# A change to a kernel

A Trainium2 kernel in raw Bass. Each change is traced through the code before it is run; then its result is given, and at the end why.

## The inputs

From the reference program:

~~~python
D_MODEL = 1024
BATCH = 1
SEQ = 256
DEPTH = 2
HEAD_DIM = 64
SWA_HEADS = 6
SWA_KV_HEADS = 2
SWA_WINDOW = 128
SWA_BLOCK = 128
SSD_HEADS = 6
SSD_HEAD_DIM = 64
SSD_D_INNER = SSD_HEADS * SSD_HEAD_DIM
SSD_GROUPS = 2
SSD_STATE = 64
SSD_CONV = 5
SSD_CHUNK = 128
DIFF_HEADS = 4
DIFF_QK_DIM = 32
DIFF_V_DIM = 2 * DIFF_QK_DIM
DIFF_Q_BLOCK = 128
N_ALIBI_HEADS = SWA_HEADS + DIFF_HEADS
A_Q_DIM = SWA_HEADS * HEAD_DIM
A_KV_DIM = SWA_KV_HEADS * HEAD_DIM
SSD_BC_DIM = SSD_GROUPS * SSD_STATE
SSD_CONV_DIM = SSD_D_INNER + 2 * SSD_BC_DIM
SSD_DT_DIM = 2 * SSD_HEADS
DIFF_QK_WIDTH = DIFF_HEADS * 2 * DIFF_QK_DIM
DIFF_V_WIDTH = DIFF_HEADS * DIFF_V_DIM
D_IN = A_Q_DIM + 2 * A_KV_DIM + SSD_D_INNER + SSD_CONV_DIM + SSD_DT_DIM + 2 * DIFF_QK_WIDTH + DIFF_V_WIDTH
D_MIX = A_Q_DIM + SSD_D_INNER + DIFF_V_WIDTH
N_EXPERT_GROUPS = 4
EXPERTS_PER_GROUP = 8
N_EXPERTS = N_EXPERT_GROUPS * EXPERTS_PER_GROUP
EXPERT_TOP_K = 2
D_FF_EXPERT = 512
NORM_EPS = 1e-6
~~~

The reference program's inputs, by name, type and shape:

~~~text
x: float32 [1, 256, 1024]
attn_norm_w: float32 [2, 1024]
w_in: float32 [2, 1024, 2444]
swa_sink: float32 [2, 6]
ssd_conv_w: float32 [2, 5, 640]
ssd_conv_b: float32 [2, 640]
ssd_dt_bias: float32 [2, 2, 6]
ssd_a_log: float32 [2, 2, 6]
ssd_d: float32 [2, 6]
ssd_norm_w: float32 [2, 384]
diff_lambda: float32 [2, 4, 32]
diff_subln_w: float32 [2, 64]
w_out: float32 [2, 1024, 1024]
ffn_norm_w: float32 [2, 1024]
w_router_group: float32 [2, 1024, 4]
b_router_group: float32 [2, 4]
w_router_expert: float32 [2, 1024, 32]
b_router_expert: float32 [2, 32]
w_gate: float32 [2, 32, 1024, 512]
w_up: float32 [2, 32, 1024, 512]
w_down: float32 [2, 32, 512, 1024]
final_norm_w: float32 [1024]
~~~

## The kernel

This version passes the check below. Parts that the changes do not touch are left out, as marked.

~~~python
import math
from contextlib import ExitStack
import concourse.bass as bass
from concourse import mybir
ALU = mybir.AluOpType
ACT = mybir.ActivationFunctionType
AX_X = mybir.AxisListType.X
F32 = mybir.dt.float32
BF16 = mybir.dt.bfloat16
I32 = mybir.dt.int32
P = 128
DEPTH, SEQ, D = 2, 256, 1024
TT = SEQ // P
KC = D // P
EPS = 1e-6
NEG = -1e30
A_H, A_KV, A_D = 6, 2, 64
REP = A_H // A_KV
WINDOW = 128
S_H, S_P, S_N, S_G, TAPS = 6, 64, 64, 2, 5
# ... lines 21 to 43 left out
PW = 512
NG, EPG = 4, 8
NE = NG * EPG
FF = 512
FC = FF // P
# ... lines 49 to 55 stand in the diff
K_AN, K_FN, K_CW, K_CB = 0, KC, 2 * KC, 2 * KC + CC * TAPS
NCOL = K_CB + CC
R_SN = 0
R_SL = R_SN + S_IN
# ... lines 60 to 67 left out
def mixer_steps():
# ... lines 69 to 74 left out
    s += [("cum",), ("xs", 0), ("xs", 1), ("cb", 0), ("cb", 1), ("xdt",)]
    s += [("row", 0, 0), ("row", 0, 1), ("sc", 0), ("vz", 0), ("sc", 1), ("nm", 0), ("row", 1, 0), ("y", 0)]
    s += [("row", 1, 1), ("sc", 2), ("nm", 1), ("vz", 1), ("row", 2, 0), ("y", 1)]
    s += [("zs", 0), ("zs", 1), ("ck", 0), ("pT", 0), ("row", 2, 1), ("ck", 1), ("pT", 1)]
    s += [("sc", 3), ("nm", 2), ("row", 3, 0), ("y", 2), ("cv",), ("oa", 0), ("pT", 2)]
    s += [("sc", 4), ("nm", 3), ("row", 3, 1), ("pT", 3), ("oa", 1)]
    s += [("sc", 5), ("nm", 4), ("row", 4, 0), ("y", 3), ("pT", 4), ("sc", 6), ("nm", 5), ("row", 4, 1), ("pT", 5), ("oa", 2)]
    s += [("sc", 7), ("row", 5, 0), ("y", 4), ("sc", 8), ("nm", 6), ("row", 5, 1), ("pT", 6), ("sc", 9), ("y", 5), ("od", 0)]
    s += [("ybn",), ("sc", 10), ("nm", 7), ("pT", 7), ("sc", 11), ("od", 1), ("yT", 0), ("yT", 1)]
# ... lines 84 to 96 stand in the diff
    return step[0] in ("xT", "xbc", "fT")
def on(engine, step):
    if engine == "pe":
        return step[0] in ON_PE
    if shared(step):
        return (step[1] % 2 == 0) == (engine == "act")
    return step[0] in (ON_DVE if engine == "dve" else ON_ACT)
# ... lines 104 to 109 left out
BANKS = 8
PE_STEPS = list(COUNT["pe"])
BANK = {}
for _s in PE_STEPS:
    BANK[_s] = len(BANK) % BANKS
# ... lines 115 to 126 stand in the diff
            return ctx.enter_context(nc.semaphore(name))
        base = [-(-nc.sbuf_base // 64) * 64]
        def sb(name, shape, dt=F32, at=None):
            size = math.prod(shape[1:]) * (2 if dt == BF16 else 4)
            here = at[0] if at is not None else base[0]
            t = nc.alloc_sbuf_tensor_at(name, shape, dt, offset=here)
            (at if at is not None else base)[0] = here + -(-size // 64) * 64
            return t
        x = sb("x", [P, TT, D])
        ring = [sb(f"ring{i}", [P, KC * FF]) for i in range(6)]
# ... lines 137 to 140 left out
        ident = sb("ident", [P, P])
        identb = sb("identb", [P, P], BF16)
        upto = sb("upto", [P, P])
        since = sb("since", [P, P])
        before = sb("before", [P, P])
        ones = sb("ones", [P, P])
        smask = sb("smask", [P, 2, P], BF16)
        dist = sb("dist", [P, TT * P + P])
# ... lines 149 to 157 stand in the diff
        q = [arena]
        xdt = sb("xdt", [P, 2, TT, S_IN], at=q)
        pbuf2 = sb("pbuf2", [P, TT, SEQ], at=q)
        hT = sb("hT", [P, KC, SEQ], at=m)
# ... lines 162 to 185 left out
        cum = sb("cum", [P, TT, 3, 2 * S_H], at=m)
# ... lines 187 to 193 left out
        m2 = [arena]
        xh = sb("xh", [P, TT, D], at=m2)
        hT2 = sb("hT2", [P, KC, SEQ], at=m2)
        st2 = sb("st2", [P, 8], at=m2)
        fnw = sb("fnw", [P, KC], at=m2)
        lgt = sb("lgt", [P, TT, NG + NE], at=m2)
        ga = sb("ga", [P, 4, TT, NG], at=m2)
        gs = sb("gs", [P, 12, TT], at=m2)
        em = sb("em", [P, 2, TT, NE], at=m2)
        ta = sb("ta", [P, TT, NE], at=m2)
        oh = sb("oh", [P, 2, TT, NE], at=m2)
# ... lines 205 to 217 stand in the diff
        actv = sb("actv", [P, GQ], at=m2)
        actT = sb("actT", [P, P], at=m2)
        ysb = sb("ysb", [P, D], at=m2)
        m3 = [m2[0]]
        fw = sb("fw", [P, D], at=m3)
        fin = sb("fin", [P, TT, D], at=m3)
        assert max(m[0], m2[0], m3[0]) <= nc.sbuf_usable_end, (m[0], m2[0], m3[0], nc.sbuf_usable_end)
        ps = [ctx.enter_context(nc.psum_tensor(f"ps{i}", [P, 512], F32)) for i in range(BANKS)]
# ... lines 226 to 231 stand in the diff
        names = ("prep_ready", "prep_mm", "prep_copied", "gate_mm", "up_mm", "exp_ready", "act_ready", "actT_mm",
# ... lines 233 to 255 stand in the diff
            x_v = x_in.rearrange("o (t p) d -> p (o t) d", p=P)
            sp_.dma_start(x[:, :, :], x_v).then_inc(x_loaded, 16)
            gate_v = w_gate.rearrange("l e (p k) f -> (l e) p (k f)", k=KC)
            up_v = w_up.rearrange("l e (p k) f -> (l e) p (k f)", k=KC)
            down_v = w_down.rearrange("l e (c p) d -> (l e) p c d", p=P)
            def load_matrix(i, ge, at, signal):
                if i < 2:
                    src = (gate_v, up_v)[i][bass.ds(ge, 1), :, :].rearrange("o p n -> p (o n)")
                    sp_.dma_start(at[:, :], src).then_inc(signal, 16)
                else:
# ... lines 266 to 274 stand in the diff
                        sp_.wait_ge(done["pe"], nth(li, "pe", LAST_USE[n - 2]))
                        sp_.sem_inc(waits_passed, 1)
                    src, (c0, w) = ((w_in, W_IN_PIECES[n]) if n < len(W_IN_PIECES)
                                    else (w_out, W_OUT_PIECES[n - len(W_IN_PIECES)]))
                    s, _ = piece_slot(n)
                    v = src[bass.ds(li, 1), :, c0:c0 + w].rearrange("o (k p) n -> p (o k) n", p=P)
                    sp_.dma_start(wm[s][:, :, 0:w], v).then_inc(piece_ready[s], 16)
                sp_.wait_ge(done["pe"], 1 + li * len(COUNT["pe"]))
# ... lines 283 to 288 stand in the diff
                              ).then_inc(params_ready, 16)
                sp_.dma_start(wr[:, :, :], w_router[bass.ds(li, 1), :, :].rearrange("o (p k) n -> p (o k) n", k=KC)
# ... lines 291 to 318 stand in the diff
            out_v = out.rearrange("o (t p) d -> p (o t) d", p=P)
            for t in range(TT):
                sp_.wait_ge(final_dve, t + 2)
                sp_.dma_start(out_v[:, t, :], fin[:, t, :]).then_inc(stored, 16)
            sp_.wait_ge(stored, 16 * TT)
        @block.gpsimd
        def _(pool):
            g = nc.gpsimd
            n = [0]
            def put(ins):
                n[0] += 1
# ... lines 330 to 335 stand in the diff
            for t in (upto, since, before, ones):
                put(g.memset(t[:, :], 1.0))
            put(g.memset(smask[:, :, :], 0.0))
            put(g.memset(prior[:, :], 0.0))
            put(g.iota(dist[:, :], pattern=[[-1, TT * P + P]], base=P, channel_multiplier=1,
                       allow_small_or_imprecise_dtypes=True))
# ... lines 342 to 351 stand in the diff
            back = [[-1, P]]
            put(g.affine_select(out=ident[:, :], in_=ident[:, :], compare_op=ALU.not_equal, fill=1.0, base=0,
                                pattern=back, channel_multiplier=1))
            put(g.affine_select(out=upto[:, :], in_=upto[:, :], compare_op=ALU.is_ge, fill=0.0, base=0,
                                pattern=row, channel_multiplier=-1))
            put(g.affine_select(out=since[:, :], in_=since[:, :], compare_op=ALU.is_ge, fill=0.0, base=0,
                                pattern=back, channel_multiplier=1))
            put(g.affine_select(out=before[:, :], in_=before[:, :], compare_op=ALU.is_ge, fill=0.0, base=-1,
                                pattern=row, channel_multiplier=-1))
            put(g.affine_select(out=smask[:, 0, :], in_=smask[:, 0, :], compare_op=ALU.is_ge, fill=NEG, base=0,
                                pattern=row, channel_multiplier=-1))
            put(g.affine_select(out=smask[:, 1, :], in_=smask[:, 1, :], compare_op=ALU.is_ge, fill=NEG, base=0,
                                pattern=back, channel_multiplier=1))
# ... lines 365 to 368 left out
            put(g.affine_select(out=distw[:, :], in_=distw[:, :], compare_op=ALU.is_ge, fill=0.0, base=P,
                                pattern=wide, channel_multiplier=1))
            put(g.affine_select(out=dist[:, :], in_=dist[:, :], compare_op=ALU.is_ge, fill=0.0, base=-P,
                                pattern=ediw, channel_multiplier=-1))
# ... lines 373 to 375 left out
            put(g.affine_select(out=distw[:, :], in_=dist[:, :], compare_op=ALU.is_ge, fill=NEG, base=P + WINDOW,
                                pattern=wide, channel_multiplier=1))
            sync()
            put(g.affine_select(out=distw[:, :], in_=distw[:, :], compare_op=ALU.is_ge, fill=NEG, base=WINDOW - P,
                                pattern=ediw, channel_multiplier=-1))
            assert n[0] == NCONST
        @block.tensor
# ... lines 383 to 406 stand in the diff
                pe.wait_ge(S["act_ready"], 1 + n)
                tr(b_up[:, P:2 * P], actv[:, :], ident[:, :]).then_inc(S["actT_mm"], 1)
            def down(S, w, n):
                pe.wait_ge(S["y_copied_act"], n)
                pe.wait_ge(S["y_copied_dve"], n)
                wv = w[:, :].rearrange("p (c d) -> p c d", c=FC)
                for c in range(FC):
                    for j in range(NQ):
# ... lines 415 to 424 stand in the diff
                def piece(n):
                    s, uses = piece_slot(n)
                    pe.wait_ge(piece_ready[s], (li * uses + n // 2 + 1) * 16)
                    return wm[s]
                for s in STEPS:
                    if not on("pe", s):
                        continue
# ... lines 432 to 438 stand in the diff
                        if s[1] == 0:
                            pe.wait_ge(done["act"], nth(li, "act", ("xn",)))
                            pe.wait_ge(done["dve"], nth(li, "dve", ("xn",)))
                        for t in range(TT):
                            last = tr(bank[:, t * P:(t + 1) * P], xn[:, t, s[1] * P:(s[1] + 1) * P], ident[:, :])
                    elif kind in ("xbc", "cq", "aq", "ak", "ck"):
                        if s == ("xbc", 0):
                            w = piece(0)
                            pe.wait_ge(done["act"], nth(li, "act", ("xT", KC - 2)))
                            pe.wait_ge(done["dve"], nth(li, "dve", ("xT", KC - 1)))
# ... lines 449 to 503 left out
                    elif kind == "row":
                        _, h, d = s
                        tri = (upto, since)[d]
                        c = d * S_H + h
                        pe.wait_ge(done["dve"], nth(li, "dve", ("cum",)))
# ... lines 509 to 537 left out
                    elif kind == "pT":
                        h = s[1]
                        pe.wait_ge(done["dve"], nth(li, "dve", ("nm", h)))
                        pb = pbuf[(h if h < A_H else A_H + 2 * (h - A_H)) % 3]
# ... lines 542 to 570 left out
                    elif kind == "out":
                        _, t, half = s
                        w = piece(5 + half)
                        pe.wait_ge(done["act"], nth(li, "act", ("cT",)))
# ... lines 575 to 588 left out
                    elif kind == "lg":
                        pe.wait_ge(done["act"], nth(li, "act", ("fT", KC // 2 - 2)))
                        pe.wait_ge(done["dve"], nth(li, "dve", ("fT", KC // 2 - 1)))
                        pe.wait_ge(params_ready, (li + 1) * 48)
                        n = NG + NE
                        for t in range(TT):
                            for k in range(KC):
                                last = mm(bank[:, t * n:(t + 1) * n], hT2[:, k, t * P:(t + 1) * P], wr[:, k, :],
                                          start=(k == 0), stop=(k == KC - 1))
                    elif kind == "rank":
                        pe.wait_ge(done["dve"], nth(li, "dve", ("route",)))
                        mm(bank[:, 0:NE], before[:, :], sel[:, 0, :], start=True, stop=True)
                        mm(bank[:, NE:2 * NE], ones[:, :], sel[:, 0, :], start=True, stop=False)
# ... lines 602 to 622 stand in the diff
                        pe.wait_ge(M["prep_copied"], 1 + 3 * g)
                        for u in range(NQ):
                            r = 3 * (u % 2)
# ... lines 626 to 665 stand in the diff
            act.wait_ge(x_loaded, 16)
            act.wait_ge(consts_ready, NCONST)
            def act_exp(S, n):
                act.wait_ge(S["gate_mm"], 1 + n)
                A(eg[:, :], b_gate[:, 0:GQ], ACT.Exp, scale=-1.0).then_inc(S["exp_ready"], 1)
# ... lines 671 to 680 stand in the diff
                act.sem_inc(waits_passed, 1)
                for s in STEPS:
                    if not on("act", s):
                        continue
                    kind = s[0]
                    bank = ps[BANK[s]] if s in BANK else None
# ... lines 687 to 742 left out
                    elif kind == "row":
                        _, h, d = s
                        c = d * S_H + h
                        act.wait_ge(done["dve"], nth(li, "dve", ("cum",)))
# ... lines 747 to 753 left out
                    elif kind == "sc":
                        u = s[1]
                        act.wait_ge(done["dve"], nth(li, "dve", ("sc", u)))
                        pb = pbuf[u % 3]
# ... lines 758 to 781 left out
                    elif kind == "cT":
                        last = A(mixT[:, 2 * REP:MC, :].rearrange("p c t -> p (c t)"), bank[:, :], ACT.Copy)
                    elif kind == "fT":
                        for a in range(2):
                            k = 2 * s[1] + a
                            last = A(hT2[:, k, :], bank[:, a * SEQ:(a + 1) * SEQ], ACT.Copy, scale=colp[:, K_FN + k:K_FN + k + 1])
                    elif kind == "route":
                        act.wait_ge(done["dve"], nth(li, "dve", ("lg",)))
# ... lines 790 to 812 stand in the diff
            act.drain()
            act.wait_ge(sums_read_dve, 1 + DEPTH)
            A(xh[:, 1, :], x[:, 1, :], ACT.Square, accum_out=st2[:, 1:2]).then_inc(final_act, 1)
        @block.vector
        def _(dve):
            v = nc.vector
            dve.wait_ge(consts_ready, NCONST)
# ... lines 820 to 836 left out
            def prep(g):
                four = [P, TT, NQ, SLOTS]
                one_hot, weighted = (p[:, :, :].rearrange("p t (e s) -> p t e s", e=NQ) for p in (Pb, Pw))
                v.tensor_tensor(one_hot, iota[:, 0:SLOTS].unsqueeze(1).unsqueeze(1).broadcast_to(four),
                                R[:, :, bass.ds(g * NQ, NQ)].unsqueeze(3).broadcast_to(four), ALU.is_equal)
                dve.drain()
                v.tensor_tensor(weighted, one_hot, W[:, :, bass.ds(g * NQ, NQ)].unsqueeze(3).broadcast_to(four), ALU.mult
                                ).then_inc(M["prep_ready"], 1)
# ... lines 845 to 852 stand in the diff
                dve.drain()
                dve.wait_ge(S["exp_ready"], 1 + n)
                v.tensor_scalar(sg[:, :], eg[:, :], 1.0, None, ALU.add)
                dve.drain()
                v.reciprocal(eg[:, :], sg[:, :])
                dve.drain()
                v.tensor_tensor(gu[:, :], eg[:, :], b_gate[:, 0:GQ], ALU.mult)
# ... lines 860 to 878 stand in the diff
                dve.sem_inc(waits_passed, 1)
                for s in STEPS:
                    if not on("dve", s):
                        continue
                    kind = s[0]
                    bank = ps[BANK[s]] if s in BANK else None
# ... lines 885 to 887 left out
                    if kind in ("sq", "sq2"):
# ... lines 889 to 892 left out
                        dve.sem_inc(waits_passed, 1)
# ... lines 894 to 992 left out
                    elif kind == "row":
                        dve.wait_ge(done["act"], nth(li, "act", s))
                        _, h, d = s
# ... lines 996 to 1011 left out
                    elif kind == "sc":
# ... lines 1013 to 1019 left out
                        pb = pbuf[u % 3]
# ... lines 1021 to 1035 left out
                    elif kind == "nm":
                        h = s[1]
                        if h < A_H:
                            u = h
                            dve.wait_ge(done["act"], nth(li, "act", ("sc", u)))
# ... lines 1041 to 1046 left out
                        else:
                            u = A_H + 2 * (h - A_H)
                            dve.wait_ge(done["act"], nth(li, "act", ("sc", u + 1)))
# ... lines 1050 to 1083 left out
                    elif kind == "out":
                        _, t, half = s
# ... lines 1086 to 1129 left out
                    elif kind == "route":
                        dve.wait_ge(done["act"], nth(li, "act", ("route",)))
# ... lines 1132 to 1139 left out
                        v.tensor_tensor(ta[:, :, :], oh[:, 1, :, :], gs[:, 9, :].unsqueeze(2).broadcast_to([P, TT, NE]), ALU.mult)
                        dve.drain()
                        v.tensor_tensor(em[:, 0, :, :], oh[:, 0, :, :], gs[:, 8, :].unsqueeze(2).broadcast_to([P, TT, NE]), ALU.mult)
                        dve.drain()
                        v.tensor_tensor(W[:, :, 0:NE], em[:, 0, :, :], ta[:, :, :], ALU.add)
                        dve.drain()
                        last = v.tensor_tensor(sel[:, :, :], oh[:, 0, :, :], oh[:, 1, :, :], ALU.add)
                    elif kind == "rank":
# ... lines 1148 to 1182 stand in the diff
                            e = li * NE + (turn * 2 + b) * NQ + u + 1
                            if u == 0:
# ... lines 1185 to 1205 stand in the diff
            dve.wait_ge(sums_read_act, 1 + DEPTH)
            dve.drain()
            v.scalar_tensor_tensor(xh[:, 0, :], x[:, 0, :], 1.0, x[:, 0, :], ALU.mult, ALU.mult, accum_out=st2[:, 0:1])
            dve.wait_ge(final_act, 1)
            rsqrt(st2, TT, 1.0 / D).then_inc(final_dve, 1)
# ... lines 1211 to 1244 left out
~~~

## The check

Each version is built for the chip and then run in the instruction-level simulator with its race detector on. The run must end, and the outputs must be finite and agree with the reference within bounds. A version can fail by a data race, a semaphore race, a deadlock, NaN or inf, wrong values, a read of memory that it has not written, or a refusal by the build. The simulator fills memory that was never written with NaN and refuses most reads of bytes that still belong to an earlier tile. The race detector takes semaphore waits and drains, with what follows from them, as order. Queue order serves between TensorE's matmuls and transposes, except in the row-tile case below; on another engine it does not order a compute instruction's write after an earlier compute instruction's read, whatever the distance. It also counts as data races, when nothing orders them, two engines on one PSUM bank and 32-partition quadrant, reads included; two matmuls from different row tiles of one tiling mode into one bank and quadrant; and two Pool instructions in which different Q7 cores both read or both write the same 16 partitions, the cores being counted from each operand's start partition. A wait on an engine's compute instruction covers its earlier compute instructions. Most reads of SBUF or PSUM bytes last written under another tensor's name are refused, padding included.

## Change 1, to the kernel above

~~~diff
--- before.py
+++ after.py
@@ -49,7 +49,7 @@
 SLOTS = 32
 NQ = P // SLOTS
 GQ, DQ = FF // NQ, D // NQ
-EXTRA = 16
+MORE = SEQ // SLOTS - 1
 HALF = KC // 2
 BATCHES = NE // NQ
 TURNS = BATCHES // 2
@@ -84,13 +84,13 @@
     s += [("sc", 12), ("nm", 8), ("pT", 8), ("sc", 13), ("od", 2), ("nm", 9), ("pT", 9), ("od", 3), ("ycn",), ("cT",)]
     s += [("out", t, h) for t in range(TT) for h in range(2)]
     s += [("sq2",), ("xn2",)] + [("fT", j) for j in range(KC // 2)]
-    s += [("lg",), ("route",), ("acc",), ("rank",), ("ov1",), ("ov2",)]
+    s += [("lg",), ("route",), ("acc",), ("rank",), ("ov",)]
     return s
 STEPS = mixer_steps()
 ON_PE = {"xT", "xbc", "dt", "cq", "aq", "ak", "cum", "xs", "cb", "row", "sc", "y", "vz", "pT", "ck", "cv", "oa", "od",
-         "yT", "cT", "out", "acc", "fT", "lg", "rank", "ov1", "ov2"}
+         "yT", "cT", "out", "acc", "fT", "lg", "rank", "ov"}
 ON_DVE = {"sq", "xn", "par", "lam", "dt", "dta", "conv", "silu", "cum", "xdt", "row", "sc", "nm", "y", "zs", "ybn", "ycn", "out", "sq2",
-          "lg", "route", "rank", "ov1", "ov2"}
+          "lg", "route", "rank", "ov"}
 ON_ACT = {"sq", "xn", "par", "lam", "dta", "silu", "row", "sc", "vz", "zs", "pT", "ck", "cv", "oa", "od", "yT", "cT", "cq",
           "aq", "ak", "xs", "cb", "sq2", "xn2", "route"}
 def shared(step):
@@ -115,12 +115,12 @@
 BANK[("acc",)] = 0
 for _j in range(KC // 2):
     BANK[("fT", _j)] = 4 + _j
-for _j, _n in enumerate(("lg", "rank", "ov1", "ov2")):
+for _j, _n in enumerate(("lg", "rank", "ov")):
     BANK[(_n,)] = 4 + _j
 def reader(step):
     if shared(step):
         return "act" if step[1] % 2 == 0 else "dve"
-    return "dve" if step[0] in ("dt", "cum", "sc", "y", "out", "lg", "rank", "ov1", "ov2") else "act"
+    return "dve" if step[0] in ("dt", "cum", "sc", "y", "out", "lg", "rank", "ov") else "act"
 def build_encoder(nc, x_in, cols, rows, w_in, w_out, w_router, w_gate, w_up, w_down, final_w, out):
     with ExitStack() as ctx:
         def sem(name):
@@ -149,9 +149,8 @@
         distw = sb("distw", [P, TT * P + P])
         iota = sb("iota", [P, SEQ])
         tie = sb("tie", [P, NE])
-        jcol = sb("jcol", [P, 2])
         prior = sb("prior", [1, 2])
-        items = sb("items", [1, 2 * EXTRA + 2], I32)
+        more = sb("more", [1, 2 * NE + 1], I32)
         arena = base[0]
         m = [arena]
         xn = sb("xn", [P, TT, D], at=m)
@@ -205,13 +204,16 @@
         sel = sb("sel", [P, TT, NE], at=m2)
         R = sb("R", [P, TT, NE + NQ], at=m2)
         W = sb("W", [P, TT, NE + NQ], at=m2)
-        cnt = sb("cnt", [NE, 12 + EXTRA], at=m2)
-        ovd = sb("ovd", [EXTRA, 2, NE], at=m2)
-        ovv = sb("ovv", [EXTRA, 2], at=m2)
+        cnt = sb("cnt", [NE, 2 + MORE], at=m2)
         Pb = sb("Pb", [P, TT, P], at=m2)
         Pw = sb("Pw", [P, TT, P], at=m2)
         PwT = [sb(f"PwT{i}", [P, TT, P], at=m2) for i in range(2)]
         xg = [sb(f"xg{i}", [P, KC, P], at=m2) for i in range(2)]
+        Pbx = sb("Pbx", [P, TT, SLOTS], at=m2)
+        Pwx = sb("Pwx", [P, TT, SLOTS], at=m2)
+        PwTx = sb("PwTx", [SLOTS, TT, P], at=m2)
+        xgx = sb("xgx", [P, KC, SLOTS], at=m2)
+        ysbx = sb("ysbx", [SLOTS, D], at=m2)
         eg = sb("eg", [P, GQ], at=m2)
         sg = sb("sg", [P, GQ], at=m2)
         gu = sb("gu", [P, GQ], at=m2)
@@ -226,6 +228,7 @@
         b_prep, b_gate, b_up, b_y = ps[4], ps[5], ps[6], ps[7]
         done = {e: sem(f"{e}_step_done") for e in ("pe", "act", "dve")}
         consts_ready, x_loaded, params_ready = sem("consts_ready"), sem("x_loaded"), sem("params_ready")
+        more_cleared = sem("more_cleared")
         piece_ready = [sem("piece_ready0"), sem("piece_ready1")]
         slot_ready = [sem(f"slot_ready{i}") for i in range(6)]
         waits_passed = sem("waits_passed")
@@ -233,23 +236,18 @@
                  "actT_copied", "down_mm", "y_copied_act", "y_copied_dve", "combined")
         M = {n: sem(n) for n in names}
         V = {n: sem("extra_" + n) for n in names}
-        extra_loaded = [sem(f"extra_loaded{i}") for i in range(3)]
         sums_read_dve, sums_read_act = sem("sums_read_dve"), sem("sums_read_act")
         final_act, final_dve, fw_loaded, stored = sem("final_act"), sem("final_dve"), sem("fw_loaded"), sem("stored")
-        NCONST = 25
+        NCONST = 23
         from_one = [*done.values(), *M.values(), *V.values(), sums_read_dve, sums_read_act]
         def nth(li, who, step):
             return 1 + li * len(COUNT[who]) + COUNT[who][step]
         def piece_slot(n):
             return n % 2, (PIECES + 1 - n % 2) // 2
-        def extras(eng):
-            n = eng.value_load(items[0:1, 2 * EXTRA:2 * EXTRA + 1], min_val=0, max_val=EXTRA)
-            before_n = eng.value_load(items[0:1, 2 * EXTRA + 1:2 * EXTRA + 2], min_val=0, max_val=DEPTH * EXTRA)
-            return n, before_n
-        def extra_item(eng, j):
-            e = eng.value_load(items[0:1, bass.ds(j, 1)], min_val=0, max_val=NE - 1)
-            r = eng.value_load(items[0:1, bass.ds(j + EXTRA, 1)], min_val=0, max_val=SEQ - SLOTS)
-            return e, r
+        def passes_before(eng, e):
+            return eng.value_load(more[0:1, bass.ds(e + NE, 1)], min_val=0, max_val=DEPTH * 2 * SEQ // SLOTS)
+        def extra_passes(eng, e):
+            return eng.value_load(more[0:1, bass.ds(e, 1)], min_val=0, max_val=MORE)
         block = ctx.enter_context(nc.Block())
         @block.sync
         def _(sp_):
@@ -266,9 +264,12 @@
                     src = down_v[bass.ds(ge, 1), :, :, :].rearrange("o p c d -> p (o c) d")
                     sp_.dma_start(at[:, :].rearrange("p (c d) -> p c d", c=FC), src).then_inc(signal, 16)
             freed = (M["gate_mm"], M["up_mm"], M["down_mm"])
-            def load_first(li, u, i):
+            def load_first(li, u, i, total):
+                sp_.wait_ge(V["combined"], 1 + total)
+                sp_.sem_inc(waits_passed, 1)
                 sp_.wait_ge(freed[i], 1 + li * NE)
                 load_matrix(i, li * NE + u, ring[3 * u + i], slot_ready[3 * u + i])
+            sp_.wait_ge(more_cleared, 1)
             with sp_.Fori(0, DEPTH) as li:
                 def load_piece(n):
                     if n >= 2:
@@ -283,6 +284,7 @@
                 sp_.sem_inc(waits_passed, 1)
                 sp_.wait_ge(done["dve"], 1 + li * len(COUNT["dve"]))
                 sp_.sem_inc(waits_passed, 1)
+                total = passes_before(sp_, NE)
                 load_piece(0)
                 sp_.dma_start(colp[:, :], cols[bass.ds(li, 1), :, :].rearrange("o p n -> p (o n)")).then_inc(params_ready, 16)
                 sp_.dma_start(rowp[:, :], rows[bass.ds(li, 1), :].rearrange("o n -> (o n)").partition_broadcast(P)
@@ -291,28 +293,18 @@
                               ).then_inc(params_ready, 16)
                 load_piece(1)
                 for n in range(2, PIECES):
-                    load_first(li, (n - 2) // 3, (n - 2) % 3)
+                    load_first(li, (n - 2) // 3, (n - 2) % 3, total)
                     load_piece(n)
-                load_first(li, 1, 2)
+                load_first(li, 1, 2, total)
+                sp_.wait_ge(done["dve"], nth(li, "dve", ("ov",)))
+                sp_.sem_inc(waits_passed, 1)
                 with sp_.Fori(1, NE // 2) as p:
                     for u in range(2):
+                        sp_.wait_ge(V["combined"], 1 + passes_before(sp_, p * 2 + u - 1))
+                        sp_.sem_inc(waits_passed, 1)
                         for i in range(3):
                             sp_.wait_ge(freed[i], 1 + li * NE + p * 2 + u - 1)
                             load_matrix(i, li * NE + p * 2 + u, ring[3 * u + i], slot_ready[3 * u + i])
-                sp_.wait_ge(done["dve"], nth(li, "dve", ("ov2",)))
-                sp_.sem_inc(waits_passed, 1)
-                n, prev = extras(sp_)
-                with sp_.If(n > 0):
-                    sp_.wait_ge(M["combined"], 1 + (li + 1) * BATCHES)
-                    sp_.sem_inc(waits_passed, 1)
-                    with sp_.Fori(0, n) as j:
-                        sp_.wait_ge(V["combined"], 1 + prev + j)
-                        sp_.sem_inc(waits_passed, 1)
-                        e, _ = extra_item(sp_, j)
-                        for i in range(3):
-                            load_matrix(i, li * NE + e, ring[i], extra_loaded[i])
-                    sp_.wait_ge(V["combined"], 1 + prev + n)
-                    sp_.sem_inc(waits_passed, 1)
             sp_.wait_ge(sums_read_dve, 1 + DEPTH)
             sp_.wait_ge(sums_read_act, 1 + DEPTH)
             sp_.dma_start(fw[:, :], final_w.partition_broadcast(P)).then_inc(fw_loaded, 16)
@@ -330,6 +322,7 @@
                 ins.then_inc(consts_ready, 1)
             def sync():
                 pool.wait_ge(consts_ready, n[0])
+            g.memset(more[:, :], 0).then_inc(more_cleared, 1)
             for signal in from_one:
                 pool.sem_inc(signal, 1)
             put(g.memset(ident[:, :], 0.0))
@@ -342,10 +335,6 @@
             put(g.iota(iota[:, :], pattern=[[1, SEQ]], base=0, channel_multiplier=0,
                        allow_small_or_imprecise_dtypes=True))
             put(g.iota(tie[:, :], pattern=[[-1, NE]], base=64, channel_multiplier=0,
-                       allow_small_or_imprecise_dtypes=True))
-            put(g.iota(jcol[:, 0:1], pattern=[[0, 1]], base=0, channel_multiplier=1,
-                       allow_small_or_imprecise_dtypes=True))
-            put(g.iota(jcol[:, 1:2], pattern=[[0, 1]], base=SLOTS, channel_multiplier=SLOTS,
                        allow_small_or_imprecise_dtypes=True))
             sync()
             row = [[1, P]]
@@ -383,24 +372,24 @@
         def _(pe):
             mm, tr = nc.tensor.matmul, nc.tensor.transpose
             pe.wait_ge(consts_ready, NCONST)
-            def prep(S, b, n, part, w):
+            def prep(S, pb, pw, n, part, w):
                 if part == 0:
                     pe.wait_ge(S["prep_ready"], 1 + n)
                     for t in range(TT):
-                        last = tr(b_prep[0:w, t * P:(t + 1) * P], Pw[:, t, 0:w], ident[:, :])
+                        last = tr(b_prep[0:w, t * P:(t + 1) * P], pw[:, t, :], ident[:, :])
                 else:
                     pe.wait_ge(S["prep_copied"], 3 * n - 2 + part)
                     for k in range(HALF):
                         for t in range(TT):
                             c = (part - 1) * HALF + k
-                            last = mm(b_prep[:, k * w:(k + 1) * w], xh[:, t, c * P:(c + 1) * P], Pb[:, t, 0:w],
+                            last = mm(b_prep[:, k * w:(k + 1) * w], xh[:, t, c * P:(c + 1) * P], pb[:, t, :],
                                       start=(t == 0), stop=(t == TT - 1))
                 last.then_inc(S["prep_mm"], 1)
-            def hidden(S, b, u, bank, w, name):
+            def hidden(S, tokens, u, bank, w, name):
                 wv = w[:, :].rearrange("p (k f) -> p k f", k=KC)
                 for k in range(KC):
                     for j in range(NQ):
-                        last = mm(bank[j * SLOTS:(j + 1) * SLOTS, 0:GQ], xg[b][:, k, u * SLOTS:(u + 1) * SLOTS], wv[:, k, j * GQ:(j + 1) * GQ],
+                        last = mm(bank[j * SLOTS:(j + 1) * SLOTS, 0:GQ], tokens[:, k, u * SLOTS:(u + 1) * SLOTS], wv[:, k, j * GQ:(j + 1) * GQ],
                                   start=(k == 0), stop=(k == KC - 1))
                 last.then_inc(S[name], 1)
             def act_transpose(S, n):
@@ -415,10 +404,10 @@
                         last = mm(b_y[j * SLOTS:(j + 1) * SLOTS, 0:DQ], actT[:, c * SLOTS:(c + 1) * SLOTS],
                                   wv[:, c, j * DQ:(j + 1) * DQ], start=(c == 0), stop=(c == FC - 1))
                 last.then_inc(S["down_mm"], 1)
-            def combine(S, b, n, w):
+            def combine(S, places, y, n):
                 for t in range(TT):
                     for h in range(2):
-                        last = mm(ps[2 * t + h][:, :], PwT[b][0:w, t, :], ysb[0:w, h * PW:(h + 1) * PW],
+                        last = mm(ps[2 * t + h][:, :], places[:, t, :], y[:, h * PW:(h + 1) * PW],
                                   start=False, stop=False, skip_group_check=True)
                 last.then_inc(S["combined"], 1)
             with pe.Fori(0, DEPTH) as li:
@@ -432,7 +421,7 @@
                     kind = s[0]
                     bank = ps[BANK[s]]
                     i = PE_STEPS.index(s)
-                    if i >= BANKS and kind not in ("acc", "fT", "lg", "rank", "ov1", "ov2"):
+                    if i >= BANKS and kind not in ("acc", "fT", "lg", "rank", "ov"):
                         held = PE_STEPS[i - BANKS]
                         pe.wait_ge(done[reader(held)], nth(li, reader(held), held))
                     if kind == "xT":
@@ -602,21 +591,17 @@
                         mm(bank[:, NE:2 * NE], before[:, :], sel[:, 1, :], start=False, stop=True)
                         for t in range(TT):
                             last = mm(bank[0:NE, 2 * NE:2 * NE + 1], sel[:, t, :], ones[:, 0:1], start=(t == 0), stop=(t == 1))
-                    elif kind == "ov1":
+                    elif kind == "ov":
                         pe.wait_ge(done["dve"], nth(li, "dve", ("rank",)))
                         pe.sem_inc(waits_passed, 1)
-                        mm(bank[0:EXTRA, 0:NE], cnt[:, 12:], upto[0:NE, 0:NE], start=True, stop=True)
-                        last = mm(bank[0:EXTRA, NE:2 * NE], cnt[:, 12:], ident[0:NE, 0:NE], start=True, stop=True)
-                    elif kind == "ov2":
-                        pe.wait_ge(done["dve"], nth(li, "dve", ("ov1",)))
-                        pe.sem_inc(waits_passed, 1)
-                        for i in range(2):
-                            mm(bank[0:1, i * EXTRA:(i + 1) * EXTRA], ovv[:, i:i + 1], ident[0:EXTRA, 0:EXTRA], start=True, stop=True)
-                        last = mm(bank[0:1, 2 * EXTRA:2 * EXTRA + 1], cnt[:, 12:13], ones[0:NE, 0:1], start=True, stop=True)
+                        mm(bank[0:1, 0:NE], cnt[:, 1:2], ident[0:NE, 0:NE], start=True, stop=True)
+                        last = mm(bank[0:1, NE:2 * NE + 1], cnt[:, 1:2], before[0:NE, 0:NE + 1], start=True, stop=True)
                     last.then_inc(done["pe"], 1)
                 g0 = li * (BATCHES + 1) + 1
                 for part in range(3):
-                    prep(M, 0, g0, part, P)
+                    prep(M, Pb, Pw, g0, part, P)
+                pe.wait_ge(done["dve"], nth(li, "dve", ("ov",)))
+                pe.sem_inc(waits_passed, 1)
                 with pe.Fori(0, TURNS) as turn:
                     for b in range(2):
                         g = g0 + turn * 2 + b
@@ -626,40 +611,40 @@
                             e = li * NE + (turn * 2 + b) * NQ + u + 1
                             used = li * (NE // 2) + turn * NQ + (b * NQ + u) // 2 + 1
                             pe.wait_ge(slot_ready[r], used * 16)
-                            hidden(M, b, u, b_gate, ring[r], "gate_mm")
+                            hidden(M, xg[b], u, b_gate, ring[r], "gate_mm")
                             pe.wait_ge(slot_ready[r + 1], used * 16)
-                            hidden(M, b, u, b_up, ring[r + 1], "up_mm")
+                            hidden(M, xg[b], u, b_up, ring[r + 1], "up_mm")
                             if u < 3:
-                                prep(M, 1 - b, g + 1, u, P)
+                                prep(M, Pb, Pw, g + 1, u, P)
                             act_transpose(M, e)
                             pe.wait_ge(slot_ready[r + 2], used * 16)
                             pe.wait_ge(M["actT_copied"], 1 + e)
                             down(M, ring[r + 2], e)
+                            n = extra_passes(pe, (turn * 2 + b) * NQ + u)
+                            prev = passes_before(pe, (turn * 2 + b) * NQ + u)
+                            with pe.If(n > 0):
+                                pe.wait_ge(M["prep_copied"], 3 * g + 1 + min(u + 1, 3))
+                                pe.sem_inc(waits_passed, 1)
+                                pe.wait_ge(M["y_copied_act"], 1 + e)
+                                pe.sem_inc(waits_passed, 1)
+                                pe.wait_ge(M["y_copied_dve"], 1 + e)
+                                pe.sem_inc(waits_passed, 1)
+                                with pe.Fori(0, n) as j:
+                                    i = prev + j + 1
+                                    for part in range(3):
+                                        prep(V, Pbx, Pwx, i, part, SLOTS)
+                                    pe.wait_ge(V["prep_copied"], 1 + 3 * i)
+                                    hidden(V, xgx, 0, b_gate, ring[r], "gate_mm")
+                                    hidden(V, xgx, 0, b_up, ring[r + 1], "up_mm")
+                                    act_transpose(V, i)
+                                    pe.wait_ge(V["actT_copied"], 1 + i)
+                                    down(V, ring[r + 2], i)
+                                    pe.wait_ge(V["y_copied_act"], 1 + i)
+                                    pe.wait_ge(V["y_copied_dve"], 1 + i)
+                                    combine(V, PwTx, ysbx, i)
                         pe.wait_ge(M["y_copied_act"], 1 + e)
                         pe.wait_ge(M["y_copied_dve"], 1 + e)
-                        combine(M, b, li * BATCHES + turn * 2 + b, P)
-                pe.wait_ge(done["dve"], nth(li, "dve", ("ov2",)))
-                pe.sem_inc(waits_passed, 1)
-                n, prev = extras(pe)
-                with pe.If(n > 0):
-                    pe.wait_ge(M["prep_copied"], 1 + 3 * (li + 1) * (BATCHES + 1))
-                    pe.sem_inc(waits_passed, 1)
-                    with pe.Fori(0, n) as j:
-                        e = prev + j + 1
-                        for part in range(3):
-                            prep(V, 0, e, part, SLOTS)
-                        pe.wait_ge(V["prep_copied"], 1 + 3 * e)
-                        pe.wait_ge(extra_loaded[0], e * 16)
-                        hidden(V, 0, 0, b_gate, ring[0], "gate_mm")
-                        pe.wait_ge(extra_loaded[1], e * 16)
-                        hidden(V, 0, 0, b_up, ring[1], "up_mm")
-                        act_transpose(V, e)
-                        pe.wait_ge(extra_loaded[2], e * 16)
-                        pe.wait_ge(V["actT_copied"], 1 + e)
-                        down(V, ring[2], e)
-                        pe.wait_ge(V["y_copied_act"], 1 + e)
-                        pe.wait_ge(V["y_copied_dve"], 1 + e)
-                        combine(V, 0, e, SLOTS)
+                        combine(M, PwT[b], ysb, li * BATCHES + turn * 2 + b)
         @block.scalar
         def _(act):
             A = nc.scalar.activation
@@ -671,10 +656,10 @@
             def actT_copy(S, n):
                 act.wait_ge(S["actT_mm"], 1 + n)
                 A(actT[:, :], b_up[:, P:2 * P], ACT.Copy).then_inc(S["actT_copied"], 1)
-            def y_copy(S, u, n):
+            def y_copy(S, y, u, n):
                 act.wait_ge(S["down_mm"], 1 + n)
                 for j in range(NQ // 2):
-                    last = A(ysb[u * SLOTS:(u + 1) * SLOTS, j * DQ:(j + 1) * DQ], b_y[j * SLOTS:(j + 1) * SLOTS, 0:DQ], ACT.Copy)
+                    last = A(y[u * SLOTS:(u + 1) * SLOTS, j * DQ:(j + 1) * DQ], b_y[j * SLOTS:(j + 1) * SLOTS, 0:DQ], ACT.Copy)
                 last.then_inc(S["y_copied_act"], 1)
             with act.Fori(0, DEPTH) as li:
                 act.wait_ge(sums_read_dve, 1 + li)
@@ -790,23 +775,25 @@
                         A(ga[:, 3, :, :], ga[:, 0, :, :], ACT.Exp)
                         last = A(gs[:, 5, :], gs[:, 4, :], ACT.Exp)
                     last.then_inc(done["act"], 1)
+                act.wait_ge(done["dve"], nth(li, "dve", ("ov",)))
+                act.sem_inc(waits_passed, 1)
                 with act.Fori(0, BATCHES) as g:
                     for u in range(NQ):
                         e = li * NE + g * NQ + u + 1
                         act_exp(M, e)
                         actT_copy(M, e)
-                        y_copy(M, u, e)
-                act.wait_ge(done["dve"], nth(li, "dve", ("ov2",)))
-                act.sem_inc(waits_passed, 1)
-                n, prev = extras(act)
-                with act.If(n > 0):
-                    with act.Fori(0, n) as j:
-                        e = prev + j + 1
-                        act_exp(V, e)
-                        actT_copy(V, e)
-                        y_copy(V, 0, e)
+                        y_copy(M, ysb, u, e)
+                        n = extra_passes(act, g * NQ + u)
+                        prev = passes_before(act, g * NQ + u)
+                        with act.If(n > 0):
+                            with act.Fori(0, n) as j:
+                                i = prev + j + 1
+                                act_exp(V, i)
+                                actT_copy(V, i)
+                                y_copy(V, ysbx, 0, i)
+                total = passes_before(act, NE)
                 act.wait_ge(M["combined"], 1 + (li + 1) * BATCHES)
-                act.wait_ge(V["combined"], 1 + prev + n)
+                act.wait_ge(V["combined"], 1 + total)
                 for h in range(2):
                     last = A(x[:, 1, h * PW:(h + 1) * PW], ps[2 + h][:, :], ACT.Copy)
                 last.then_inc(sums_read_act, 1)
@@ -845,8 +832,8 @@
             def prep_extra(e, r0):
                 for t in range(TT):
                     rank = R[:, t, bass.ds(e, 1)]
-                    v.tensor_scalar(Pb[:, t, 0:SLOTS], iota[:, bass.ds(r0, SLOTS)], rank, None, ALU.is_equal)
-                    last = v.tensor_scalar(Pw[:, t, 0:SLOTS], iota[:, bass.ds(r0, SLOTS)], rank, W[:, t, bass.ds(e, 1)],
+                    v.tensor_scalar(Pbx[:, t, :], iota[:, bass.ds(r0, SLOTS)], rank, None, ALU.is_equal)
+                    last = v.tensor_scalar(Pwx[:, t, :], iota[:, bass.ds(r0, SLOTS)], rank, W[:, t, bass.ds(e, 1)],
                                            ALU.is_equal, ALU.mult)
                 last.then_inc(V["prep_ready"], 1)
             def activate(S, n):
@@ -860,19 +847,19 @@
                 dve.drain()
                 dve.wait_ge(S["up_mm"], 1 + n)
                 v.tensor_tensor(actv[:, :], gu[:, :], b_up[:, 0:GQ], ALU.mult).then_inc(S["act_ready"], 1)
-            def prep_copy(S, b, n, part, w):
+            def prep_copy(S, places, tokens, n, part, w):
                 dve.wait_ge(S["prep_mm"], 3 * n - 1 + part)
                 if part == 0:
-                    last = v.tensor_copy(PwT[b][0:w, :, :].rearrange("p t c -> p (t c)"), b_prep[0:w, 0:SEQ])
+                    last = v.tensor_copy(places[:, :, :].rearrange("p t c -> p (t c)"), b_prep[0:w, 0:SEQ])
                 else:
                     ks = slice((part - 1) * HALF, part * HALF)
-                    last = v.tensor_tensor(xg[b][:, ks, 0:w], b_prep[:, 0:HALF * w].rearrange("p (k c) -> p k c", k=HALF),
+                    last = v.tensor_tensor(tokens[:, ks, :], b_prep[:, 0:HALF * w].rearrange("p (k c) -> p k c", k=HALF),
                                            fnw[:, ks].unsqueeze(2).broadcast_to([P, HALF, w]), ALU.mult)
                 last.then_inc(S["prep_copied"], 1)
-            def y_copy(S, u, n):
+            def y_copy(S, y, u, n):
                 dve.wait_ge(S["down_mm"], 1 + n)
                 for j in range(NQ // 2, NQ):
-                    last = v.tensor_copy(ysb[u * SLOTS:(u + 1) * SLOTS, j * DQ:(j + 1) * DQ], b_y[j * SLOTS:(j + 1) * SLOTS, 0:DQ])
+                    last = v.tensor_copy(y[u * SLOTS:(u + 1) * SLOTS, j * DQ:(j + 1) * DQ], b_y[j * SLOTS:(j + 1) * SLOTS, 0:DQ])
                 last.then_inc(S["y_copied_dve"], 1)
             with dve.Fori(0, DEPTH) as li:
                 dve.wait_ge(sums_read_act, 1 + li)
@@ -1148,35 +1135,23 @@
                         v.tensor_copy(cnt[:, 0:1], bank[0:NE, 2 * NE:2 * NE + 1])
                         v.scalar_tensor_tensor(R[:, :, 0:NE], bank[:, 0:2 * NE].rearrange("p (t e) -> p t e", t=TT), 1.0,
                                                sel[:, :, :], ALU.add, ALU.mult)
-                        over = SEQ // SLOTS - 1
                         dve.drain()
                         v.tensor_scalar(R[:, :, 0:NE], R[:, :, 0:NE], -1.0, None, ALU.add)
                         dve.drain()
-                        v.tensor_scalar(cnt[:, 4:4 + over], iota[0:NE, SLOTS:SEQ:SLOTS], cnt[:, 0:1], None, ALU.is_lt)
-                        dve.drain()
-                        v.tensor_reduce(cnt[:, 1:2], cnt[:, 4:4 + over], AX_X, ALU.add)
-                        dve.drain()
-                        last = v.tensor_copy(cnt[:, 12:], cnt[:, 1:2].broadcast_to([NE, EXTRA]))
-                    elif kind == "ov1":
-                        v.tensor_scalar(ovd[:, 0, :], bank[0:EXTRA, 0:NE], jcol[0:EXTRA, 0:1], None, ALU.is_le)
-                        dve.drain()
-                        v.tensor_tensor(ovd[:, 1, :], ovd[:, 0, :], bank[0:EXTRA, NE:2 * NE], ALU.mult)
-                        dve.drain()
-                        v.tensor_reduce(ovv[:, 0:2], ovd[:, :, :], AX_X, ALU.add)
-                        dve.drain()
-                        last = v.tensor_scalar(ovv[:, 1:2], ovv[:, 1:2], -float(SLOTS), jcol[0:EXTRA, 1:2], ALU.mult, ALU.add)
-                    elif kind == "ov2":
-                        if True:
-                            v.tensor_copy(items[0:1, 0:2 * EXTRA + 1], bank[0:1, 0:2 * EXTRA + 1])
-                            v.tensor_copy(items[0:1, 2 * EXTRA + 1:2 * EXTRA + 2], prior[:, 0:1])
-                            dve.drain()
-                            last = v.tensor_tensor(prior[:, 0:1], prior[:, 0:1], bank[0:1, 2 * EXTRA:2 * EXTRA + 1], ALU.add)
+                        v.tensor_scalar(cnt[:, 2:], iota[0:NE, SLOTS:SEQ:SLOTS], cnt[:, 0:1], None, ALU.is_lt)
+                        dve.drain()
+                        last = v.tensor_reduce(cnt[:, 1:2], cnt[:, 2:], AX_X, ALU.add)
+                    elif kind == "ov":
+                        v.tensor_copy(more[0:1, 0:NE], bank[0:1, 0:NE])
+                        v.tensor_scalar(more[0:1, NE:], bank[0:1, NE:2 * NE + 1], prior[:, 0:1], None, ALU.add)
+                        dve.drain()
+                        last = v.tensor_tensor(prior[:, 0:1], prior[:, 0:1], bank[0:1, 2 * NE:2 * NE + 1], ALU.add)
                     last.then_inc(done["dve"], 1)
                 dve.drain()
                 g0 = li * (BATCHES + 1) + 1
                 prep(0)
                 for part in range(3):
-                    prep_copy(M, 0, g0, part, P)
+                    prep_copy(M, PwT[0], xg[0], g0, part, P)
                 with dve.Fori(0, TURNS) as turn:
                     for b in range(2):
                         for u in range(NQ):
@@ -1185,21 +1160,22 @@
                                 prep(turn * 2 + b + 1)
                             activate(M, e)
                             if u < 3:
-                                prep_copy(M, 1 - b, g0 + turn * 2 + b + 1, u, P)
-                            y_copy(M, u, e)
-                dve.drain()
-                n, prev = extras(dve)
-                with dve.If(n > 0):
-                    with dve.Fori(0, n) as j:
-                        e = prev + j + 1
-                        ex, r0 = extra_item(dve, j)
-                        prep_extra(ex, r0)
-                        for part in range(3):
-                            prep_copy(V, 0, e, part, SLOTS)
-                        activate(V, e)
-                        y_copy(V, 0, e)
+                                prep_copy(M, PwT[1 - b], xg[1 - b], g0 + turn * 2 + b + 1, u, P)
+                            y_copy(M, ysb, u, e)
+                            ex = (turn * 2 + b) * NQ + u
+                            n = extra_passes(dve, ex)
+                            prev = passes_before(dve, ex)
+                            with dve.If(n > 0):
+                                with dve.Fori(0, n) as j:
+                                    i = prev + j + 1
+                                    prep_extra(ex, (j + 1) * SLOTS)
+                                    for part in range(3):
+                                        prep_copy(V, PwTx, xgx, i, part, SLOTS)
+                                    activate(V, i)
+                                    y_copy(V, ysbx, 0, i)
+                total = passes_before(dve, NE)
                 dve.wait_ge(M["combined"], 1 + (li + 1) * BATCHES)
-                dve.wait_ge(V["combined"], 1 + prev + n)
+                dve.wait_ge(V["combined"], 1 + total)
                 for h in range(2):
                     last = v.tensor_copy(x[:, 0, h * PW:(h + 1) * PW], ps[h][:, :])
                 last.then_inc(sums_read_dve, 1)
~~~

### Trace

1. The hunks in order.
- `EXTRA` goes and `MORE = 7` comes. Steps `ov1`, `ov2` become `ov`, PSUM bank 6.
- `jcol` and `items` go; `more` [1,65] I32 comes. `cnt` becomes [32,9], `ovd`/`ovv` go, and `Pbx, Pwx, PwTx, xgx, ysbx` come in m2.
- `more_cleared` comes, `extra_loaded` goes, `NCONST` 25→23.
- SP reads pass counts and guards ring slots 0–5 with `V["combined"]`.
- Pool clears `more`.
- PE, ACT and DVE helpers take buffers as arguments, and extra passes move directly after each expert, using the loaded ring slots and banks 4–7, then 0–3.
- DVE `rank`/`ov` form the counts. The final reads wait for `1 + total`.

2. Constants. Two `jcol` puts are removed and the `more` memset increments only `more_cleared`, so 25−2 = 23. `consts_ready` increments follow the memset on Pool, so a wait for 23 covers it. The memset is on partition 0 only, so only core 0 writes `more`.

3. Counts. `iota[0:NE, SLOTS:SEQ:SLOTS]` is 32, 64, …, 224: seven values for `cnt[:, 2:]`, seven columns. Count 33 gives one pass, 256 gives seven, equal to `max_val`. `cnt[:,1:2]` is written by the reduce, after drains, before PE waits for `rank`.

4. Prefix. `before` is 1 where column > partition. `mm(bank[0:1, NE:2 * NE + 1], cnt[:, 1:2], before[0:NE, 0:NE + 1])` gives column j the sum over experts below j, and column 32 the whole total. The identity product gives the counts. Two groups with start=True share bank 6, but each is one matmul and `first_mm` clears bits, not data, as the Trainium skill's PSUM page states. DVE adds `prior` to all 33 prefixes, drains, then adds column 64 to `prior`. Layer 0 starts from the put memset. Both column ranges of `more` are written: 0:32 and 32:65. A layer has 512 selections, so at most 16 passes; the bound 32 holds for two layers.

5. Bank 6 at `ov`: was fT 2 read? The `lg` step waits for ACT's fT 2 and DVE's fT 3. The later `hidden` into bank 6 follows PE's wait for DVE's `ov`. Bank 5 held `rank`, read before `ov`. Closed.

6. Does any engine read `more` too early, or does DVE overwrite it too early? SP's first `total` follows `more_cleared`; in layer 1 it follows `done["dve"] >= 1 + len`, whose last step is `ov`. ACT, PE and SP wait for `ov` before their inner reads; DVE drains. For the overwrite: ACT's reads precede `sums_read_act`, PE's precede its last `combine`, and both are awaited by DVE. SP's read of `total` precedes its own parameter DMAs of the same layer, and its inner reads precede those of the next layer. The DVE `params_ready` wait is in left-out lines; PE's printed `params_ready` wait in `lg` leads by `done["pe"]` to DVE's `lg`, route and so to `ov`. Closed.

7. Ring reuse. At p=1,u=0 expert 2 goes to slots 0–2, last used by expert 0. SP waits `V["combined"] >= 1 + before[1]`, all passes of expert 0. At p=8,u=1 (expert 17) it uses before[16], through expert 15. At p=15,u=1 (expert 31) it uses before[30], through expert 29. `freed` asks 1+32li+30, met when expert 29's main pass ends. First loads of layer 1 ask for all layer-0 passes through `total`. In layer 0, `total` is 0 and V's initial 1 meets it. `slot_ready` still gets one 16 per expert load.

8. Could SP's wait close a cycle? Experts 0 and 1 are loaded before SP waits for `ov`. PE's extra passes use loaded slots and wait only on ACT and DVE. No cycle.

9. Extra pass on bank 4. At layer 0, expert 0: g=1, u=0, wait M `prep_copied` 3+1+1=5. Initial 1, three copies for g=1 give 4, next batch's part 0 gives 5. DVE does that copy before its y copy and extras. At u=2: 7; at u=3: 7, already met. Last batch g=8, u=3: 28 = 1+27. V pass i=1: `prep_ready` 2; parts 1 and 2 ask 2 and 3; the end asks 4. Initial 1 plus three copies matches. DVE's `prep_mm` waits are 2, 3, 4.

10. Banks 5, 6, 7 between M and V. PE's `act_transpose` wait on `act_ready` follows DVE's reads of gate and up, and DVE's `exp_ready` wait covers ACT's read. `M["actT_copied"]` covers ACT's read of bank 6. The new waits for both y copies at 1+e release bank 7: after expert 0, 2 from initial 1. After V, PE has waited for V `actT_copied`, `prep_copied` and both y copies, so the next M writes are free too. Bank 7 reads split by quadrant: ACT 0–63, DVE 64–127. ACT's final reads cover banks 2 and 3, DVE's 0 and 1.

11. Shared SBUF. `eg` is rewritten by ACT after V `gate_mm`, which PE issues after M `act_ready`. `actv` is rewritten after V `up_mm`, past the M transpose. `actT` is rewritten after V `actT_mm`, past M `down`. `sg` and `gu` have drains.

12. New buffers. `Pbx`/`Pwx` are rewritten after DVE waited for V `prep_mm` part 2. `PwTx` is rewritten after V `prep_mm` part 0 of the next pass, which PE issues past the previous `combine`; `ysbx` after V `down_mm`, also past it. First reads: `PwTx` 256 columns are fully copied, `xgx` in two halves of four, `ysbx` columns 0–511 by ACT and 512–1023 by DVE. Each is written under its own name.

13. Indices. j=0 reads iota 32:64; j=6 reads 224:256, within 256. Non-members have R = −1 and never match. The extra product is K=32, rows 0–31, and accumulates on banks 0–3 like the main product.

14. The end. DVE and ACT wait for `1 + total`, total including `prior`; with no overflow it is the initial 1. Every increment of V comes from PE in order. The next layer's arena writes follow these waits.

15. Space. m2 gains 256+256+1024+1024+4096 = 6656, loses 384; `base` gains 64. Formed sizes: m3 about 57216 above arena. The arena itself, with two 16 KiB `wm` buffers assumed, is about 148.5 thousand bytes plus `rowp`. For the m3 chain that gives 205760 plus `rowp`, against about 212,800 usable. The width of `rowp` is left out, so a fit is likely, not certain.

16. Registers. Eight unrolled copies of two `value_load` calls now stand in the PE and DVE loops. The printed code shows no register limit, and the Trainium skill does not say; a residual risk only.

17. Weighing. No data or semaphore fault was found. The riskiest access is the reuse of bank 7 and the ring slots by inline passes, closed by `pe.wait_ge(M["y_copied_dve"], 1 + e)` and SP's `passes_before(sp_, p * 2 + u - 1)`. Build refusal over space or registers is the main remaining way to fail. The forecast is a pass.

Verdict before the run: it passes the check (chance of passing: 77 in 100).

### Result

The version passed the check.

## Why change 1 passed

A near version read memory that it had not written, or went out of bounds:

~~~text
RuntimeError: Attempt to read data for sbuf tensor more_73 (id: 30) accessed memory that's uninitialized
~~~

From that version to this one:

~~~diff
--- before.py
+++ after.py
@@ -229,4 +229,5 @@
         done = {e: sem(f"{e}_step_done") for e in ("pe", "act", "dve")}
         consts_ready, x_loaded, params_ready = sem("consts_ready"), sem("x_loaded"), sem("params_ready")
+        more_cleared = sem("more_cleared")
         piece_ready = [sem("piece_ready0"), sem("piece_ready1")]
         slot_ready = [sem(f"slot_ready{i}") for i in range(6)]
@@ -238,5 +239,5 @@
         sums_read_dve, sums_read_act = sem("sums_read_dve"), sem("sums_read_act")
         final_act, final_dve, fw_loaded, stored = sem("final_act"), sem("final_dve"), sem("fw_loaded"), sem("stored")
-        NCONST = 24
+        NCONST = 23
         from_one = [*done.values(), *M.values(), *V.values(), sums_read_dve, sums_read_act]
         def nth(li, who, step):
@@ -269,4 +270,5 @@
                 sp_.wait_ge(freed[i], 1 + li * NE)
                 load_matrix(i, li * NE + u, ring[3 * u + i], slot_ready[3 * u + i])
+            sp_.wait_ge(more_cleared, 1)
             with sp_.Fori(0, DEPTH) as li:
                 def load_piece(n):
@@ -321,4 +323,5 @@
             def sync():
                 pool.wait_ge(consts_ready, n[0])
+            g.memset(more[:, :], 0).then_inc(more_cleared, 1)
             for signal in from_one:
                 pool.sem_inc(signal, 1)
@@ -334,5 +337,4 @@
             put(g.iota(tie[:, :], pattern=[[-1, NE]], base=64, channel_multiplier=0,
                        allow_small_or_imprecise_dtypes=True))
-            put(g.memset(more[:, :], 0))
             sync()
             row = [[1, P]]
~~~

SP is the easiest place to break. In layer 0, `total = passes_before(sp_, NE)` reads `more` before any `ov` step has written it. The waits just ahead of it, `sp_.wait_ge(done["pe"], 1 + li * len(COUNT["pe"]))` and its `done["dve"]` twin, ask only for 1. Pool's `pool.sem_inc(signal, 1)` over `from_one` supplies that 1, so neither wait proves that `more` was cleared. SP has no printed wait on `consts_ready`.

Here `g.memset(more[:, :], 0).then_inc(more_cleared, 1)` signals on the memset's own completion, and `sp_.wait_ge(more_cleared, 1)` precedes SP's loop.

The near version had `put(g.memset(more[:, :], 0))` far later in Pool's stream, after the `from_one` increments, and signalled only `consts_ready`. SP could pass its waits and load `more` first. The message, "sbuf tensor more_73 ... uninitialized", names the tensor but not the reader; SP's layer-0 `total` is the likely one, since the other engines wait for `NCONST` first. The rule comes from the code and the check: a read on another engine needs a wait that passes only once the write is complete. The PSUM page adds that an increment on a sequencer-only instruction such as a trailing `nop` is no completion signal for an engine instruction still in flight.

On a chip. No chip run of this version is shown, and a pass in the simulator leaves that open.

The trace in hindsight. The forecast was right. Step 6 decided it: "SP's first `total` follows `more_cleared`". Step 14 is false in "Every increment of V comes from PE in order": `V["prep_ready"]` is raised by DVE and `V["exp_ready"]` by ACT, and Pool gives each V semaphore its first 1. The later increments of `V["combined"]` do all come from PE, in order, which is what the final waits need. Step 15 rested on assumed `wm` buffers and an unseen `rowp` width, step 16 on an unknown register limit; the pass settles both for the build. Step 6 left DVE's `params_ready` wait unseen but found another path.

To carry over. When a change makes an engine read a buffer in the first trip, before its regular writer has run, check that a wait (or, on the clearing engine itself, a drain) orders this read after the clearing instruction's completion. Waits met by initial increments that can be issued before the clear has completed do not count.
